# A change to a kernel

A Trainium2 kernel in raw Bass. Each change is traced through the code before it is run; then its result is given, and at the end why.

## The inputs

From the reference program:

~~~python
D_MODEL = 1024
BATCH = 1
SEQ = 256
DEPTH = 2
N_MIXERS = 2
SSM_EXPAND = 2
SSM_D_INNER = SSM_EXPAND * D_MODEL
SSM_HEADDIM = 64
SSM_N_HEADS = SSM_D_INNER // SSM_HEADDIM
SSM_N_GROUPS = 8
SSM_HEADS_PER_GROUP = SSM_N_HEADS // SSM_N_GROUPS
SSM_D_STATE = 128
SSM_CONV_K = 4
SSM_CHUNK = 128
SSM_CONV_DIM = SSM_D_INNER + 2 * SSM_N_GROUPS * SSM_D_STATE
SSM_IN_DIM = SSM_D_INNER + SSM_CONV_DIM + SSM_N_HEADS
ATTN_HEAD_DIM = 64
ATTN_N_HEADS = D_MODEL // (2 * ATTN_HEAD_DIM)
ATTN_V_DIM = 2 * ATTN_HEAD_DIM
ATTN_QKV_DIM = 3 * D_MODEL
ROT_DIM = ATTN_HEAD_DIM // 4
ROPE_THETA = 500000.0
Q_BLOCK = 128
MOE_GROUPS = 4
MOE_EXPERTS_PER_GROUP = 8
MOE_N_EXPERTS = MOE_GROUPS * MOE_EXPERTS_PER_GROUP
MOE_TOP_K = 2
MOE_D_FF = 512
MOE_BLOCK = 128
DEEPNORM_ALPHA = (2 * DEPTH) ** 0.25
DEEPNORM_BETA = (8 * DEPTH) ** -0.25
NORM_EPS = 1e-5
N_SSM_LAYERS = (DEPTH + N_MIXERS - 1) // N_MIXERS
N_ATTN_LAYERS = DEPTH // N_MIXERS
HEAD_DIM = 64
HEADS_MLA = 4
HEADS_DIL = 8
def setup_inputs(seed=0):
    out = dict(first_inputs(seed))
    for name, value in second_inputs(seed + 1).items():
        if name != "x":
            out[name + "_2"] = value
    return out
def setup_inputs(seed=0):
    import zlib
    import numpy as np
    out = dict(_drawn_inputs(seed))
    spreads = {}
    factors = {'ssm_d': 3.168,
     'attn_lam_k2': 3.386,
     'attn_subln_w': 3.959,
     'g_q_lat_2': 8.0,
     'g_kv_lat_2': 7.961,
     'conv_b_2': 4.396,
     'g_final_2': 2.778}
    for name, (base, spread) in spreads.items():
        noise = np.random.default_rng([zlib.crc32(name.encode()), seed]).standard_normal(out[name].shape)
        drawn = base * np.exp(spread * noise) if base else spread * noise
        out[name] = __import__('jax').numpy.asarray(drawn.astype(out[name].dtype))
    for name, factor in factors.items():
        out[name] = (out[name] * factor).astype(out[name].dtype)
    return out
~~~

## The kernel

This version passes the check below. Parts that the changes do not touch are left out, as marked.

~~~python
from contextlib import ExitStack
import concourse.bass as bass
from concourse import mybir
P = 128
SEQ, D = 256, 1024
TT = SEQ // P
KD = D // P
F32 = mybir.dt.float32
I32 = mybir.dt.int32
U32 = mybir.dt.uint32
ALU = mybir.AluOpType
ACT = mybir.ActivationFunctionType
# ... lines 13 to 19 left out
RSQRT_GUESS = float(0x5F3759DF)
NEG = -1e30
RING_SLOTS, CHUNK = 6, 4096
# ... lines 23 to 26 left out
NE, EG, NG, FF = 32, 8, 4, 512
CAP = 32
# ... lines 29 to 33 left out
C_ID, C_TRIU, C_STRIU, C_ONES, C_IOTA4 = 0, 128, 256, 384, 512
# ... lines 35 to 39 left out
        self.sem, self.base = ctx.enter_context(nc.semaphore(name)), 0
# ... lines 41 to 46 left out
        self.sem, self.eng, self.n, self.loop = ctx.enter_context(nc.semaphore(name)), eng, 0, None
# ... lines 48 to 56 left out
class Ring:
    def __init__(self, ctx, nc, buf):
        self.buf, self.chunks, self.issued, self.released = buf, [], 0, {}
        self.loaded = [ctx.enter_context(nc.semaphore(f"slot{s}_loaded")) for s in range(RING_SLOTS)]
# ... lines 61 to 70 left out
    def issue(self, sp, upto):
        for c in range(self.issued, min(upto, len(self.chunks))):
            if c >= RING_SLOTS:
                sp.wait_ge(*self.released[c - RING_SLOTS])
            sp.dma_start(self.dst(c, self.chunks[c].shape), self.chunks[c]).then_inc(self.loaded[c % RING_SLOTS], 16)
        self.issued = max(self.issued, min(upto, len(self.chunks)))
    def arrived(self, pe, c, turn=0):
        pe.wait_ge(self.loaded[c % RING_SLOTS], 16 * (c // RING_SLOTS + 1 + turn))
# ... lines 79 to 82 left out
def hybrid_stack(nc, t):
    out = t["out"]
    ctx = ExitStack()
    with ctx:
        def sb(name, cols, dt=F32):
            return ctx.enter_context(nc.sbuf_tensor(name, [P, cols], dt))
# ... lines 89 to 245 left out
        with nc.Block() as block:
            @block.sync
            def _(sp):
                sp.dma_start(h, t["x"][0].rearrange("(a p) n -> p a n", p=P)).then_inc(loaded_x.sem, 16)
                sp.dma_start(cst[:, :], t["constants"]).then_inc(loaded_x.sem, 16)
# ... lines 251 to 595 left out
        W4 = 4 * CAP
# ... lines 597 to 601 left out
        OVER = [{n: sem(f"over{layer}_" + n) for n in ("loaded", "shifted", "slots", "picked", "xg", "gateup", "silu", "hidden",
                                                       "turned", "hT", "down", "dest", "rows")} for layer in range(2)]
        ticked = [sem("ticked0"), sem("ticked1")]
        NECOL = NE + 2
        def moe(layer, lnp_g, lnp_b, router_norm_done=None):
# ... lines 607 to 611 left out
            xg = area(2920, 2, KD * CAP + 2)
            sg = area(3436, 2, 256)
            hid = area(3948, 2, 256)
            hT = area(4460, 2, 2, 2 * CAP)
            rows = area(4716, 2, 256)
            pos1 = area(5228, TT, NECOL)
# ... lines 618 to 625 left out
            cnt = area(5812, 2)
# ... lines 627 to 634 left out
            def step_slots(dve, s, v, prev, b, e, pos):
                if prev:
                    dve.wait_ge(s["picked"].sem, prev(s["picked"]))
                for tt in range(TT):
                    ins = nc.vector.tensor_scalar(slots[:, b, tt, :], cst[:, C_IOTA4:C_IOTA4 + W4],
                                                  pos[:, tt, bass.ds(e, 1)], None, ALU.is_equal)
                ins.then_inc(s["slots"].sem, 1)
            def step_pick(pe, s, v, prev, b, e):
# ... lines 643 to 645 left out
                for k in range(KD):
                    for tt in range(TT):
                        nc.tensor.matmul(ps[:, b, k * CAP:(k + 1) * CAP], h[:, tt, k * P:(k + 1) * P],
                                         slots[:, b, tt, 0:CAP], start=(tt == 0), stop=(tt == TT - 1))
                for tt in range(TT):
                    mm = nc.tensor.matmul(ps[:, b, KD * CAP:KD * CAP + 2], slots[:, b, tt, :],
# ... lines 652 to 654 left out
            def step_xg(act, s, v, prev, b):
# ... lines 656 to 659 left out
                nc.scalar.activation(xg[:, b, :], ps[:, b, 0:KD * CAP + 2], ACT.Copy).then_inc(s["xg"].sem, 1)
            def step_gateup(pe, s, v, prev, b, wg, wu):
# ... lines 662 to 664 left out
                for k in range(KD):
                    for j in range(4):
                        w = (wg, wu)[j // 2]
                        mm = nc.tensor.matmul(ps[j * CAP:(j + 1) * CAP, 2 + b, 0:256], xg[:, b, k * CAP:(k + 1) * CAP],
# ... lines 669 to 688 left out
                                          ident[64:128, 64:128], start=True, stop=True)
                mm.then_inc(s["turned"].sem, 1)
            def step_hT(dve, s, v, prev, b):
                dve.wait_ge(s["turned"].sem, v(s["turned"]))
                if prev:
                    dve.wait_ge(s["down"].sem, prev(s["down"]))
                nc.vector.tensor_copy(hT[:, b, :, :], ps[:, 4 + b, 0:128].rearrange("p (a b) -> p a b", a=2))\
                    .then_inc(s["hT"].sem, 1)
            def step_down(pe, s, v, prev, b, wd):
                pe.wait_ge(s["hT"].sem, v(s["hT"]))
                if prev:
                    pe.wait_ge(s["rows"].sem, prev(s["rows"]))
                for k in range(4):
                    for j in range(4):
                        mm = nc.tensor.matmul(ps[j * CAP:(j + 1) * CAP, 6 + b, 0:256],
                                              hT[:, b, k % 2, (k // 2) * CAP:(k // 2 + 1) * CAP],
                                              wd[:, k, j * 256:(j + 1) * 256], start=(k == 0), stop=(k == 3))
                mm.then_inc(s["down"].sem, 1)
            def step_dest(dve, s, v, prev, b, stored_before):
                dve.wait_ge(s["xg"].sem, v(s["xg"]))
                if prev:
                    dve.wait_ge(s["rows"].sem, prev(s["rows"]))
                if stored_before is not None:
                    dve.wait_ge(y_st[b].sem, stored_before)
                nc.vector.tensor_copy(wcol[:, b:b + 1], xg[:, b, KD * CAP + 1:KD * CAP + 2])
                nc.vector.tensor_tensor(dest[:, b:b + 1].bitcast(I32), xg[:, b, KD * CAP:KD * CAP + 1],
                                        cst[:, C_JCOL:C_JCOL + 1], ALU.add).then_inc(s["dest"].sem, 1)
            def step_rows(dve, s, v, b, stored_before):
                dve.wait_ge(s["down"].sem, v(s["down"]))
                dve.wait_ge(s["dest"].sem, v(s["dest"]))
                if stored_before is not None:
                    dve.wait_ge(y_st[b].sem, stored_before)
                nc.vector.tensor_scalar(rows[:, b, :], ps[:, 6 + b, 0:256], wcol[:, b:b + 1], None, ALU.mult)\
                    .then_inc(s["rows"].sem, 1)
            def step_store(pool, s, v, b, last_row, step):
                pool.wait_ge(s["dest"].sem, v(s["dest"]))
                pool.wait_ge(s["rows"].sem, v(s["rows"]))
                if not (isinstance(step, int) and step == 0):
                    pool.wait_ge(ticked[layer].sem, step)
                nc.gpsimd.tensor_tensor(tick, cst[0:1, 0:1], cst[0:1, 0:1], ALU.mult).then_inc(ticked[layer].sem, 1)
                nc.gpsimd.indirect_dma_start(moe_rows[layer], bass.IndirectOffsetOnAxis(
                    ap=dest[:, b:b + 1].bitcast(I32), axis=0), rows[:, b, :], None, bounds_check=last_row,
                    oob_is_err=False).then_inc(y_st[b].sem, 16)
            def pair_view(pair, b):
                e = 2 * pair + b
                v = lambda s: s.at(e + 1)
                prev = None if isinstance(pair, int) and pair == 0 else (lambda s: s.at(e - 1))
                before = None if prev is None else 16 * pair
                return e, v, prev, before
            def next_view(pair, b):
                return pair_view(pair, 1) if b == 0 else pair_view(pair + 1, 0)
            def over_view(z):
                return lambda s: s.at(z + 1)
            for e in (NE - 2, NE - 1):
                ring.release(first + 3 * e, m["gateup"], e + 1)
                ring.release(first + 3 * e + 1, m["gateup"], e + 1)
                ring.release(first + 3 * e + 2, m["down"], e + 1)
            wf = {b: [ring.rows8(first + 3 * b), ring.rows8(first + 3 * b + 1), ring.rows4(first + 3 * b + 2)]
                  for b in range(2)}
            with nc.Block() as block:
                @block.sync
                def _(sp):
                    sp.dma_start(wr[:, :, 0:NG], t["moe_w_group"][layer].rearrange("(k p) n -> p k n", p=P))\
                        .then_inc(router_loaded.sem, 16)
                    sp.dma_start(wr[:, :, NG:NG + NE], t["moe_w_expert"][layer].rearrange("(k p) n -> p k n", p=P))\
                        .then_inc(router_loaded.sem, 16)
                    sp_ln_params(sp, lnp, lnp_g, lnp_b)
                    with sp.Fori(1, NE // 2) as pair:
                        for b in range(2):
                            e = 2 * pair + b
                            for part, name in enumerate(("moe_w_gate", "moe_w_up", "moe_w_down")):
                                c = first + 3 * b + part
                                w = t[name][layer, bass.ds(e, 1)]
                                if part == 2:
                                    src, dst = w.rearrange("a (k p) n -> p (a k) n", p=P), ring.rows4(c)
                                else:
                                    src, dst = w.rearrange("a (k p) n -> p (a k) n", p=P), ring.rows8(c)
                                done = m["down"] if part == 2 else m["gateup"]
                                sp.wait_ge(done.sem, done.at(e - 1))
                                sp.dma_start(dst, src).then_inc(ring.loaded[c % RING_SLOTS], 16)
# ... lines 769 to 775 stand in the diff
                        with sp.Fori(1, SEQ // CAP) as r:
                            with sp.Fori(0, NE) as e:
                                z = (r - 1) * NE + e
                                sp.wait_ge(y_st[0].sem, 16 * (NE // 2) + 16 * z)
                                for part, name in enumerate(("moe_w_gate", "moe_w_up", "moe_w_down")):
                                    w = t[name][layer, bass.ds(e, 1)].rearrange("a (k p) n -> p (a k) n", p=P)
                                    dst = ring.rows4(first + part) if part == 2 else ring.rows8(first + part)
                                    sp.dma_start(dst, w).then_inc(o["loaded"].sem, 16)
                        sp.wait_ge(y_st[0].sem, 16 * (NE // 2) + 16 * (SEQ // CAP - 1) * NE)
                        sp.dma_start(cnt[0:1, 1:2], t["constants"][0:1, 0:1]).then_inc(o["loaded"].sem, 16)
                    for b in range(2):
                        sp.wait_ge(y_st[b].sem, 16 * (NE // 2))
                    for tt in range(TT):
                        sp.dma_start(pairs[:, tt, :, :].rearrange("p j d -> p (j d)"),
                                     moe_rows[layer][8 * P * tt:8 * P * (tt + 1), :].rearrange(
                                         "(p j) d -> p (j d)", p=P)).then_inc(pairs_loaded.sem, 16)
                    ring.issue(sp, first + 3 * NE + RING_SLOTS)
                @block.tensor
                def _(pe):
                    pe_turn(pe, h)
                    pe.wait_ge(router_loaded.sem, router_loaded.at(32))
                    pe.wait_ge(turned_copied.sem, turned_copied.at(4))
                    for tt in range(TT):
                        for k in range(KD):
                            mm = nc.tensor.matmul(ps[:, 4, tt * 36:(tt + 1) * 36], xT[:, k, tt * P:(tt + 1) * P],
                                                  wr[:, k, :], start=(k == 0), stop=(k == KD - 1))
                    mm.then_inc(route_pe.sem, 1)
                    pe.wait_ge(route_dve.sem, route_dve.at(5))
                    nc.tensor.matmul(ps[:, 5, 0:NE], striu, both[:, 0, :], start=True, stop=True)
                    nc.tensor.matmul(ps[:, 5, NE:2 * NE], striu, both[:, 1, :], start=True, stop=False)
                    nc.tensor.matmul(ps[:, 5, NE:2 * NE], ones, both[:, 0, :], start=False, stop=True)
                    nc.tensor.matmul(ps[:, 5, 64:64 + NE], ones, both[:, 0, :], start=True, stop=False)
                    nc.tensor.matmul(ps[:, 5, 64:64 + NE], ones, both[:, 1, :], start=False, stop=True)\
                        .then_inc(route_pe.sem, 1)
                    pe.wait_ge(route_dve.sem, route_dve.at(7))
                    def expert(pair, b):
                        e, v, prev, before = pair_view(pair, b)
                        for part in range(2):
                            ring.arrived(pe, first + 3 * b + part, pair)
                        step_gateup(pe, m, v, prev, b, wf[b][0], wf[b][1])
                        if not (isinstance(pair, int) and pair == NE // 2):
                            e1, v1, prev1, _ = next_view(pair, b)
                            step_pick(pe, m, v1, prev1, 1 - b, e1)
                        step_turn(pe, m, v, prev, b)
                        ring.arrived(pe, first + 3 * b + 2, pair)
                        step_down(pe, m, v, prev, b, wf[b][2])
                    step_pick(pe, m, lambda s: s.at(1), None, 0, 0)
                    expert(0, 0)
                    expert(0, 1)
                    with pe.Fori(1, NE // 2) as pair:
# ... lines 826 to 832 stand in the diff
                                v = over_view(z)
                                pe.wait_ge(o["loaded"].sem, 48 * (z + 1))
                                step_pick(pe, o, v, None, 0, e)
                                step_gateup(pe, o, v, None, 0, wf[0][0], wf[0][1])
                                step_turn(pe, o, v, None, 0)
                                step_down(pe, o, v, None, 0, wf[0][2])
                @block.scalar
                def _(act):
                    for tt in range(TT):
                        act.wait_ge(route_dve.sem, route_dve.at(1 + 2 * tt))
                        nc.scalar.activation(t8[:, tt, 0, 0:NG], lg[:, tt, 0:NG], ACT.Exp, bias=r1[:, tt, 1:2],
                                             accum_out=r1[:, tt, 2:3]).then_inc(route_act.sem, 1)
                        act.wait_ge(route_dve.sem, route_dve.at(2 + 2 * tt))
                        nc.scalar.activation(t8[:, tt, 1, :], esel[:, tt, :], ACT.Exp, bias=r1[:, tt, 4:5],
                                             accum_out=r1[:, tt, 5:6]).then_inc(route_act.sem, 1)
                    def expert(pair, b):
                        e, v, prev, before = pair_view(pair, b)
                        step_silu(act, m, v, prev, b)
                        e1, v1, prev1, _ = next_view(pair, b)
                        step_xg(act, m, v1, prev1, 1 - b)
                    step_xg(act, m, lambda s: s.at(1), None, 0)
                    expert(0, 0)
                    expert(0, 1)
                    with act.Fori(1, NE // 2) as pair:
                        expert(pair, 0)
# ... lines 858 to 864 stand in the diff
                                step_xg(act, o, v, None, 0)
                                step_silu(act, o, v, None, 0)
                @block.gpsimd
                def _(pool):
                    last_row = pool.to_reg(8 * SEQ - 1)
                    for b in range(2):
                        step_store(pool, m, pair_view(0, b)[1], b, last_row, b)
                    with pool.Fori(1, NE // 2) as pair:
                        for b in range(2):
# ... lines 874 to 880 stand in the diff
                @block.vector
                def _(dve):
                    dve_turn(dve, xT)
                    V(nc.vector.memset(t8, -1.0))
                    V(nc.vector.memset(pos1, 0.0))
                    V(nc.vector.memset(info.rearrange("p a b c -> p (a b c)"), 0.0))
                    dve.wait_ge(route_pe.sem, route_pe.at(1))
                    V(nc.vector.tensor_copy(lg, ps[:, 4, 0:72].rearrange("p (a b) -> p a b", a=TT)))
                    for tt in range(TT):
                        top, at = t8[:, tt, 2, :], t8[:, tt, 3, :].bitcast(U32)
                        ptop, pat = t8[:, tt, 4, :], t8[:, tt, 5, :].bitcast(U32)
                        c = [r1[:, tt, i:i + 1] for i in range(16)]
                        V(nc.vector.reduce_max(c[0], lg[:, tt, 0:NG], AX_X))
                        nc.vector.tensor_scalar(c[1], c[0], -1.0, None, ALU.mult).then_inc(route_dve.sem, 1)
                        dve.wait_ge(route_act.sem, route_act.at(2 * tt + 1))
                        V(nc.vector.reciprocal(c[3], c[2]))
                        V(nc.vector.tensor_scalar(t8[:, tt, 0, 0:NG], t8[:, tt, 0, 0:NG], c[3], None, ALU.mult))
                        V(nc.vector.max(top, t8[:, tt, 0, :]))
                        V(nc.vector.max_index(at, top, t8[:, tt, 0, :]))
                        V(nc.vector.tensor_copy(c[6], at[:, 0:1]))
                        V(nc.vector.tensor_scalar(c[7], c[6], 0.0, None, ALU.is_equal))
                        V(nc.vector.tensor_scalar(esel[:, tt, :], lg[:, tt, NG:NG + EG], c[7], None, ALU.mult))
                        for g in range(1, NG):
                            V(nc.vector.tensor_scalar(c[7], c[6], float(g), None, ALU.is_equal))
                            V(nc.vector.scalar_tensor_tensor(esel[:, tt, :], lg[:, tt, NG + g * EG:NG + (g + 1) * EG],
                                                             c[7], esel[:, tt, :], ALU.mult, ALU.add))
                        V(nc.vector.reduce_max(c[8], esel[:, tt, :], AX_X))
                        nc.vector.tensor_scalar(c[4], c[8], -1.0, None, ALU.mult).then_inc(route_dve.sem, 1)
                        dve.wait_ge(route_act.sem, route_act.at(2 * tt + 2))
                        V(nc.vector.reciprocal(c[9], c[5]))
                        V(nc.vector.tensor_scalar(t8[:, tt, 1, :], t8[:, tt, 1, :], c[9], None, ALU.mult))
                        V(nc.vector.max(ptop, t8[:, tt, 1, :]))
                        V(nc.vector.max_index(pat, ptop, t8[:, tt, 1, :]))
                        V(nc.vector.tensor_tensor(c[10], ptop[:, 0:1], ptop[:, 1:2], ALU.add))
                        V(nc.vector.reciprocal(c[11], c[10]))
                        V(nc.vector.tensor_tensor(c[11], c[11], top[:, 0:1], ALU.mult))
                        V(nc.vector.tensor_scalar(r1[:, tt, 12:14], ptop[:, 0:2], c[11], None, ALU.mult))
                        V(nc.vector.tensor_copy(r1[:, tt, 14:16], pat[:, 0:2]))
                        V(nc.vector.tensor_scalar(c[6], c[6], float(EG), None, ALU.mult))
                        V(nc.vector.tensor_scalar(r1[:, tt, 14:16], r1[:, tt, 14:16], c[6], None, ALU.add))
                        for j in range(2):
                            V(nc.vector.tensor_scalar(chosen[:, tt, j, :], cst[:, C_IOTA:C_IOTA + NE], c[14 + j], None,
                                                      ALU.is_equal))
                        V(nc.vector.tensor_tensor(both[:, tt, :], chosen[:, tt, 0, :], chosen[:, tt, 1, :], ALU.add))
                        V(nc.vector.tensor_scalar(info[:, tt, 0:NE, 1], chosen[:, tt, 0, :], c[12], None, ALU.mult))
                        V(nc.vector.scalar_tensor_tensor(info[:, tt, 0:NE, 1], chosen[:, tt, 1, :], c[13],
                                                         info[:, tt, 0:NE, 1], ALU.mult, ALU.add))
                        V(nc.vector.tensor_scalar(info[:, tt, 0:NE, 0], both[:, tt, :],
                                                  cst[:, C_TOK8 + tt:C_TOK8 + tt + 1], None, ALU.mult))
                        V(nc.vector.scalar_tensor_tensor(info[:, tt, 0:NE, 0], chosen[:, tt, 1, :], 4.0,
                                                         info[:, tt, 0:NE, 0], ALU.mult, ALU.add))
                    nc.vector.memset(cnt[:, 1:2], 0.0).then_inc(route_dve.sem, 1)
                    dve.wait_ge(route_pe.sem, route_pe.at(2))
                    for tt in range(TT):
                        V(nc.vector.scalar_tensor_tensor(pos1[:, tt, 0:NE], ps[:, 5, tt * NE:(tt + 1) * NE], 1.0,
                                                         both[:, tt, :], ALU.add, ALU.mult))
                    nc.vector.reduce_max(cnt[:, 0:1], ps[:, 5, 64:64 + NE], AX_X).then_inc(route_dve.sem, 1)
                    dve.wait_ge(route_dve.sem, route_dve.at(6))
                    nc.vector.tensor_copy(cnti[:, 0:1], cnt[:, 0:1]).then_inc(route_dve.sem, 1)
                    def expert(pair, b):
                        e, v, prev, before = pair_view(pair, b)
                        e1, v1, prev1, before1 = next_view(pair, b)
                        step_slots(dve, m, v1, prev1, 1 - b, e1, pos1)
                        step_hidden(dve, m, v, prev, b)
                        step_dest(dve, m, v1, prev1, 1 - b, before1)
                        step_hT(dve, m, v, prev, b)
                        step_rows(dve, m, v, b, before)
                    step_slots(dve, m, lambda s: s.at(1), None, 0, 0, pos1)
                    step_dest(dve, m, lambda s: s.at(1), None, 0, None)
                    expert(0, 0)
                    expert(0, 1)
                    with dve.Fori(1, NE // 2) as pair:
# ... lines 953 to 961 stand in the diff
                                v = over_view(z)
                                dve.wait_ge(o["loaded"].sem, 48 * (z + 1))
                                dve.wait_ge(o["shifted"].sem, r)
                                step_slots(dve, o, v, None, 0, e, pos1)
                                step_dest(dve, o, v, None, 0, None)
                                step_hidden(dve, o, v, None, 0)
                                step_hT(dve, o, v, None, 0)
                                step_rows(dve, o, v, 0, None)
                    dve.wait_ge(pairs_loaded.sem, pairs_loaded.at(32))
                    for tt in range(TT):
                        V(nc.vector.scalar_tensor_tensor(h[:, tt, :], h[:, tt, :], ALPHA, pairs[:, tt, 0, :],
                                                         ALU.mult, ALU.add))
                    for tt in range(TT):
                        V(nc.vector.tensor_tensor(h[:, tt, :], h[:, tt, :], pairs[:, tt, 1, :], ALU.add))
                    dve_layer_norm(dve, lnp)
            turn_done()
            for s, n in ((route_pe, 2), (route_act, 4), (route_dve, 7), (router_loaded, 32), (pairs_loaded, 32),
                         (ln_loaded, 32)):
                s.advance(n)
            for name, s in m.items():
                s.advance(NE + 1 if name in ("slots", "picked", "xg", "dest") else NE)
        moe(0, t["ln_ffn_g"][0], t["ln_ffn_b"][0])
        projected, projected_copied = sem("projected"), sem("projected_copied")
        jobs_turned, jobs_copied = sem("jobs_turned"), sem("jobs_copied")
        def pe_project(pe, chunks):
            for q, c in enumerate(chunks):
                n_cols = ring.chunks[c].shape[2]
                w = ring.rows8(c, n_cols)
                ring.arrived(pe, c)
                for tt in range(TT):
                    n = 2 * q + tt
                    if n >= 4:
                        pe.wait_ge(projected_copied.sem, projected_copied.at(n - 3))
                    for k in range(KD):
                        mm = nc.tensor.matmul(ps[:, n % 4, 0:n_cols], xT_att[:, k, tt * P:(tt + 1) * P], w[:, k, :],
                                              start=(k == 0), stop=(k == KD - 1))
                    mm.then_inc(projected.sem, 1)
        def act_project(act, chunks, dst):
            for q, c in enumerate(chunks):
                n_cols = ring.chunks[c].shape[2]
                for tt in range(TT):
                    n = 2 * q + tt
                    act.wait_ge(projected.sem, projected.at(n + 1))
                    nc.scalar.activation(dst[:, tt, q * 512:q * 512 + n_cols], ps[:, n % 4, 0:n_cols], ACT.Copy)\
                        .then_inc(projected_copied.sem, 1)
        def release_projected(chunks):
            for q, c in enumerate(chunks):
                ring.release(c, projected, 2 * q + 2)
        def project_done(chunks):
            projected.advance(2 * len(chunks))
            projected_copied.advance(2 * len(chunks))
        def pe_jobs(pe, jobs, first=0):
            for m, (blocks, dst, gain) in enumerate(jobs, first):
                if m >= 4:
                    pe.wait_ge(jobs_copied.sem, jobs_copied.at(m - 3))
                n_rows = blocks[0].shape[1]
                for i, src in enumerate(blocks):
                    mm = nc.tensor.transpose(ps[0:n_rows, m % 4, i * P:(i + 1) * P], src, ident)
                mm.then_inc(jobs_turned.sem, 1)
        def dve_jobs(dve, jobs, first=0):
            for m, (blocks, dst, gain) in enumerate(jobs, first):
                dve.wait_ge(jobs_turned.sem, jobs_turned.at(m + 1))
                src = ps[0:blocks[0].shape[1], m % 4, 0:len(blocks) * P]
                if len(dst.shape) == 3:
                    src = src.rearrange("p (a b) -> p a b", a=dst.shape[1])
                if gain is None:
                    ins = nc.vector.tensor_copy(dst, src)
                else:
                    ins = nc.vector.tensor_scalar(dst, src, gain, None, ALU.mult)
                ins.then_inc(jobs_copied.sem, 1)
        def jobs_done(n):
            jobs_turned.advance(n)
            jobs_copied.advance(n)
        def rope(x, heads, half, cos, sin, tmp):
            r1, r2 = x[:, :, 0:half], x[:, :, half:2 * half]
            c = cos.unsqueeze(1).to_broadcast([P, heads, half])
            s = sin.unsqueeze(1).to_broadcast([P, heads, half])
            t = [tmp[:, i * heads * half:(i + 1) * heads * half].rearrange("p (a b) -> p a b", a=heads)
                 for i in range(4)]
            nc.vector.tensor_tensor(t[0], r1, c, ALU.mult)
# ... lines 1042 to 1583 left out
                            if n >= 4:
                                pe.wait_ge(up_summed.sem, up_summed.at(n - 3))
                            for k in range(KD):
                                mm = nc.tensor.matmul(ps[:, n % 4, 0:SEQ], w[:, k, k4 * P:(k4 + 1) * P], xT_mlp[:, k, :],
                                                      start=(k == 0), stop=(k == KD - 1))
                            mm.then_inc(up_ready.sem, 1)
                    pe.wait_ge(up_done.sem, up_done.at(FT2))
                    pe_sum_chunks(pe, c_dn2[l], lambda k, tt: gT[:, k, tt * P:(tt + 1) * P])
                @block.scalar
                def _(act):
                    act_squares(act, junk_mlp)
                    def begin(n):
                        act.wait_ge(up_ready.sem, up_ready.at(n + 1))
                        wait_acc_free(act, n)
                        nc.scalar.activation(acc2[:, n % 2, :], ps[:, n % 4, 0:SEQ], ACT.Identity,
                                             bias=bias2[:, n:n + 1], scale=taps2[2][:, n:n + 1])\
                            .then_inc(up_begun.sem, 1)
                    for n in range(HALF_UP):
                        begin(n)
                        if 1 <= n <= FT2:
                            act.wait_ge(up_summed.sem, up_summed.at(n))
                            nc.scalar.activation(gT[:, n - 1, :], acc2[:, (n - 1) % 2, :], ACT.Silu)\
                                .then_inc(gate_done.sem, 1)
                @block.gpsimd
                def _(pool):
                    for n in range(FT2):
                        pool.wait_ge(gate_done.sem, gate_done.at(n + 1))
                        pool.wait_ge(up_summed.sem, up_summed.at(FT2 + n + 1))
                        nc.gpsimd.tensor_tensor(gT[:, n, :], gT[:, n, :], acc2[:, (FT2 + n) % 2, :], ALU.mult)\
                            .then_inc(up_done.sem, 1)
                @block.vector
                def _(dve):
                    dve_scale(dve, tn_mlp)
                    dve_turn_scaled(dve, xT_mlp, g_mlp)
                    for n in range(HALF_UP):
                        dve.wait_ge(up_begun.sem, up_begun.at(n + 1))
                        for j in (1, 0):
                            acc = acc2[:, n % 2, 2 - j:SEQ]
                            ins = nc.vector.scalar_tensor_tensor(acc, ps[:, n % 4, 0:SEQ - 2 + j],
                                                                 taps2[j][:, n:n + 1], acc, ALU.mult, ALU.add)
                            if j:
                                V(ins)
                        ins.then_inc(up_summed.sem, 1)
                    dve.wait_ge(summed.sem, summed.at(6))
                    for tt in range(TT):
                        for half in range(2):
                            hs = h[:, tt, half * 512:(half + 1) * 512]
                            ins = nc.vector.tensor_tensor(hs, hs, ps[:, 4 + 2 * tt + half, :], ALU.add)
                    V(ins)
            turn_done()
            for s, n in ((squared, 1), (scaled, 1), (up_ready, HALF_UP), (up_begun, HALF_UP), (up_summed, HALF_UP),
                         (gate_done, FT2), (up_done, FT2), (summed, 6)):
                s.advance(n)
        for l in range(2):
            attention_layer(l)
            mlp_layer(l)
        g_final = area(0, D)
        result = area(2048, TT, D)
        with nc.Block() as block:
            @block.sync
            def _(sp):
                sp.dma_start(g_final, t["g_final_2"].partition_broadcast(P)).then_inc(final_loaded.sem, 16)
                sp.wait_ge(final_done.sem, 1)
                sp.dma_start(out[0].rearrange("(a p) n -> p a n", p=P), result).then_inc(final_stored.sem, 16)
                sp.wait_ge(final_stored.sem, 16)
            @block.scalar
            def _(act):
                act_squares(act, junk_mlp)
            @block.vector
            def _(dve):
                dve_scale(dve, result)
                dve.wait_ge(scaled.sem, scaled.at(1))
                dve.wait_ge(final_loaded.sem, 16)
                nc.vector.tensor_tensor(result, result, g_final.unsqueeze(1).to_broadcast([P, TT, D]), ALU.mult)\
                    .then_inc(final_done.sem, 1)
def shape_constants():
    import numpy as np
    c = np.zeros((P, C_ALL), np.float32)
    i, j = np.arange(P)[:, None], np.arange(P)[None, :]
    c[:, C_ID:C_ID + P] = i == j
# ... lines 1664 to 1670 stand in the diff
        c[:, C_TOK8 + tt] = 8 * (P * tt + np.arange(P)) - 4 * 1024
    c[:, C_INVF:C_INVF + 8] = np.float32(500000.0) ** (-np.arange(0, 16, 2, dtype=np.float32) / np.float32(16))
    c[:, C_CAUS0:C_CAUS0 + P] = np.where(j <= i, 0, NEG)
    k = np.arange(SEQ)[None, :]
    for tt, col, n in ((0, C_MUL0, P), (1, C_MUL1, SEQ)):
        q = P * tt + i
        dist = q - k[:, :n]
        c[:, col:col + n] = (dist >= 0) * ((dist <= 128) * 1.0 + (dist % 4 == 0) + (dist % 16 == 0))
    c[:, C_WIN1:C_WIN1 + SEQ] = np.where(c[:, C_MUL1:C_MUL1 + SEQ] > 0, 0, NEG)
    c[:, C_CAUS1:C_CAUS1 + SEQ] = np.where(k <= P + i, 0, NEG)
    col = C_ROPE
    for tt in range(TT):
        for dim in (32, 16, 8):
            inv = np.float32(500000.0) ** (-np.arange(0, dim, 2, dtype=np.float32) / np.float32(dim))
            ang = (P * tt + np.arange(P, dtype=np.float32))[:, None] * inv[None, :].astype(np.float32)
            for table in (np.cos(ang), np.sin(ang)):
                c[:, col:col + dim // 2] = table
                col += dim // 2
    return c
_INS = ["x", "positions", "ln_mix_g", "ln_mix_b", "ln_ffn_g", "ln_ffn_b", "ssm_w_in", "ssm_conv_w", "ssm_conv_b",
        "ssm_dt_bias", "ssm_a_log", "ssm_d", "ssm_norm_w", "ssm_w_out", "attn_w_qkv", "attn_lam_q1", "attn_lam_k1",
        "attn_lam_q2", "attn_lam_k2", "attn_subln_w", "attn_w_o", "moe_w_group", "moe_w_expert", "moe_w_gate",
        "moe_w_up", "moe_w_down", "g_attn_2", "w_in_2", "g_q_lat_2", "w_uq_2", "g_kv_lat_2", "w_ukv_2", "w_o_2",
        "g_ffn_2", "w_up_2", "conv_w_2", "conv_b_2", "w_down_2", "g_final_2"]
def kernel(**inputs):
    import numpy as _np
    import concourse.bacc as _bacc
    from concourse import mybir as _mybir
    from concourse.bass_utils import run_bass_kernel_spmd as _run
    nc = _bacc.Bacc("TRN2", target_bir_lowering=False, num_devices=1)
    arrays, tensors = {}, {}
    for name in _INS + ["constants"]:
        a = shape_constants() if name == "constants" else _np.ascontiguousarray(inputs[name])
        arrays[f"in_{name}_dram"] = a
        tensors[name] = nc.dram_tensor(f"in_{name}_dram", a.shape, _mybir.dt.from_np(a.dtype),
                                       kind="ExternalInput").ap()
    tensors["out"] = nc.dram_tensor("out_0_dram", (1, SEQ, D), F32, kind="ExternalOutput").ap()
    hybrid_stack(nc, tensors)
    r = _run(nc, [arrays], core_ids=[0])
    return r.results[0]["out_0_dram"]
~~~

## The check

Each version is built for the chip and then run in the instruction-level simulator with its race detector on. The run must end, and the outputs must be finite and agree with the reference within bounds. A version can fail by a data race, a semaphore race, a deadlock, NaN or inf, wrong values, a read of memory that it has not written, or a refusal by the build. The simulator fills memory that was never written with NaN and refuses most reads of bytes that still belong to an earlier tile. The race detector takes semaphore waits and drains, with what follows from them, as order. Queue order serves between TensorE's matmuls and transposes, except in the row-tile case below; on another engine it does not order a compute instruction's write after an earlier compute instruction's read, whatever the distance. It also counts as data races, when nothing orders them, two engines on one PSUM bank and 32-partition quadrant, reads included; two matmuls from different row tiles of one tiling mode into one bank and quadrant; and two Pool instructions in which different Q7 cores both read or both write the same 16 partitions, the cores being counted from each operand's start partition. A wait on an engine's compute instruction covers its earlier compute instructions. Most reads of SBUF or PSUM bytes last written under another tensor's name are refused, padding included.

## Change 1, to the kernel above

~~~diff
--- before.py
+++ after.py
@@ -769,7 +769,7 @@
                     ring.issued = first + 3 * NE
                     sp.wait_ge(route_dve.sem, route_dve.at(7))
                     crowded = sp.value_load(cnti[0:1, 0:1], min_val=0, max_val=SEQ)
-                    with sp.If(crowded > CAP):
+                    with sp.If(crowded > 16):
                         for part in range(3):
                             done = m["down"] if part == 2 else m["gateup"]
                             sp.wait_ge(done.sem, done.at(NE))
@@ -826,7 +826,7 @@
                         expert(pair, 0)
                         expert(pair, 1)
                     crowded = pe.value_load(cnti[0:1, 0:1], min_val=0, max_val=SEQ)
-                    with pe.If(crowded > CAP):
+                    with pe.If(crowded > 16):
                         with pe.Fori(1, SEQ // CAP) as r:
                             with pe.Fori(0, NE) as e:
                                 z = (r - 1) * NE + e
@@ -858,7 +858,7 @@
                         expert(pair, 1)
                     act.wait_ge(route_dve.sem, route_dve.at(7))
                     crowded = act.value_load(cnti[0:1, 0:1], min_val=0, max_val=SEQ)
-                    with act.If(crowded > CAP):
+                    with act.If(crowded > 16):
                         with act.Fori(1, SEQ // CAP) as r:
                             with act.Fori(0, NE) as e:
                                 v = over_view((r - 1) * NE + e)
@@ -874,7 +874,7 @@
                             step_store(pool, m, pair_view(pair, b)[1], b, last_row, 2 * pair + b)
                     pool.wait_ge(route_dve.sem, route_dve.at(7))
                     crowded = pool.value_load(cnti[0:1, 0:1], min_val=0, max_val=SEQ)
-                    with pool.If(crowded > CAP):
+                    with pool.If(crowded > 16):
                         with pool.Fori(1, SEQ // CAP) as r:
                             with pool.Fori(0, NE) as e:
                                 step_store(pool, o, over_view((r - 1) * NE + e), 0, last_row, r * NE + e)
@@ -953,9 +953,9 @@
                         expert(pair, 0)
                         expert(pair, 1)
                     crowded = dve.value_load(cnti[0:1, 0:1], min_val=0, max_val=SEQ)
-                    with dve.If(crowded > CAP):
+                    with dve.If(crowded > 16):
                         with dve.Fori(1, SEQ // CAP) as r:
-                            nc.vector.tensor_scalar(pos1[:, :, 0:NE], pos1[:, :, 0:NE], -float(CAP), None, ALU.add)\
+                            nc.vector.tensor_scalar(pos1[:, :, 0:NE], pos1[:, :, 0:NE], -16.0, None, ALU.add)\
                                 .then_inc(o["shifted"].sem, 1)
                             with dve.Fori(0, NE) as e:
                                 z = (r - 1) * NE + e
@@ -1664,7 +1664,7 @@
     c[:, C_TRIU:C_TRIU + P] = i <= j
     c[:, C_STRIU:C_STRIU + P] = i < j
     c[:, C_ONES:C_ONES + P] = 1
-    c[:, C_IOTA4:C_IOTA4 + P] = j % CAP + 1
+    c[:, C_IOTA4:C_IOTA4 + P] = np.where(j % CAP < 16, j % CAP + 1, -999)
     c[:, C_IOTA:C_IOTA + NE] = np.arange(NE)
     c[:, C_JCOL] = 4 * 1024 + np.arange(P) // CAP
     for tt in range(TT):
~~~

### Trace

**1. Hunks in order.**
- SP, PE, ACT, Pool and DVE guards: `crowded > CAP` (32) becomes `crowded > 16`. Each opens the overflow loops, which use semaphores `o[...]`, `y_st[0]` and `ticked[layer]`, the b=0 halves of slots, xg, sg, hid, hT, rows, dest and wcol, and banks 0, 2, 4 and 6.
- DVE shift: pos1 columns 0:32 get -16.0 per round instead of -32.
- `shape_constants`: C_IOTA4 columns become `j % 32 + 1` for `j % 32 < 16`, else -999. It stays 128 wide.

**2. Do all engines take the same branch?** All five load `cnti[0:1, 0:1]`, whose write raises route_dve to 7. SP, ACT and Pool wait for at(7) directly before the load, and PE waits for at(7) earlier. DVE has no direct wait, but its load follows `step_rows`, which waits on m["down"]. PE raised that after its own at(7) wait. All five guards carry the same literal, so no engine is left alone in the loop.

**3. Do the windows tile the positions?** pos1 is (earlier tokens + 1) for a chosen token and 0 otherwise. The main pass matches 1..16. Round 1 subtracts 16 and matches old 17..32; round 4 matches 65..80; round 7 matches 113..128. No position is taken twice and none up to 128 is missed. With the old constant 1..32 and a shift of 16, rows would repeat; the -999 entries prevent that.

**4. Can -999 match?** Unchosen entries are 0, then -16, ..., -112. Chosen entries lie between 1-112 and 256. The padding columns 32 and 33 stay 0 from `memset(pos1, 0.0)`. None equals -999, so the upper half of each 32-slot block is all zero.

**5. What do empty slots do?** Their xg columns are sums of zero products, finite and written by the matmul. Info is 0, so dest = 4096 + p//32, above last_row = 2047, and `oob_is_err=False` drops it. A real slot gives 8·token - 4096 + 4·j + 4096 + p//32, at most 8·255+4+3 = 2047. The one constant feeds both `slots[..., 0:CAP]` and the 128-wide info pick, so row and destination agree.

**6. Is 128 enough?** The old rounds reached 256, so generality shrinks. There are 256 tokens × 2 choices over 32 experts, a mean of 16. The setup factors shown scale no router weight. Over 128 would need half of all tokens on one expert. That is unlikely, though the router distribution is not printed. A maximum above 16 is nearly certain, so the overflow body runs and has to be sound itself.

**7. Overflow counts, first trip (r=1, e=0, z=0).** SP waits y_st[0] ≥ 256, which is 16 main stores at 16 each. Three DMAs bring o["loaded"] to 48. PE and DVE wait for 48; DVE also waits shifted ≥ 1, incremented just before. DVE raises slots to 1, PE picked, ACT xg, DVE dest. PE gateup, ACT silu, DVE hidden, PE turned, DVE hT, PE down and DVE rows follow. Pool waits ticked ≥ 32, and the main pass made 32 ticks. The store lifts y_st[0] to 272.

**8. Does program order deadlock?** DVE issues slots, dest, hidden, hT, rows. PE issues pick, gateup, turn, down. ACT issues xg, silu. dest needs only xg, which needs picked; hidden then needs silu. Every producer stands ahead of its consumer. Some step wait lines are left out.

**9. Middle and last trips.** For r=4, e=5, z=101: SP waits 256+1616 = 1872, loaded reaches 48·102 = 4896, and Pool waits ticked 133 = 32+101. For r=7, e=31, z=223: SP waits 3824, loaded is 10752, ticked is 255. The final SP wait is 256+16·7·32 = 3840, exactly 240 stores. The counts still use SEQ//CAP = 8 throughout; no bound was changed on one engine only.

**10. Reuse with prev=None.** Could z+1 overwrite data of z? SP issues z+1 weights only after store z has its full 16. The Trainium skill's DMA page says the data has landed only at the full increment. Store z waited on rows and dest, rows waited on down, and that chain covers the pick, xg, silu, hidden and hT accesses. PE and DVE start z+1 on o["loaded"] 48(z+2), so slots, xg, banks 0, 2, 4, 6 and rows are ordered. ACT is reached through picked.

**11. Entry from the main pass.** The lookahead for e=32 writes slots[0], xg[0] and dest[0]. DVE's `step_dest` waits for xg 33, which covers pick 33 and slots 33. It also waits y_st[0] for the old dest reader. The WAW on wcol[0] and dest[0] follows DVE's wait for down 32: PE had waited on hT 32, issued after dest 33. pos1's shift writes after the slots reads, ordered by xg 33; between rounds the down wait in `step_rows` orders it. The weight slots of `first` to `first + 2` are protected by gateup and down at(32).

**12. Shift read after write.** `dve.wait_ge(o["shifted"].sem, r)` stands before `step_slots`, so pos1 is not read stale. The shift's own input was last written a round earlier and its completion was awaited.

**13. Semaphore race?** o["loaded"] receives three DMAs for one target, with all 48 needed. The next increments follow store z, after both waiters passed. y_st[0] takes one store at a time inside the loop.

**14. Exit.** The pairs load follows y_st[0] ≥ 3840 and y_st[1] ≥ 256, so every overflow row is in. `ring.issue` comes afterwards, so new weights do not cut into wf[0]. The last `cnt[0:1, 1:2]` DMA raises loaded to 10768 and no printed line waits for it. Whether a later area reuses those bytes unordered is decided in left-out lines; this residual risk counts only if the original data never entered the branch.

**15. Forecast.** The threshold, shift and constant fit together, and unused slots are discarded. The riskiest new access is the repeated use of the b=0 buffers without prev waits; SP's `sp.wait_ge(y_st[0].sem, 16 * (NE // 2) + 16 * z)` closes it. Remaining doubts are the unawaited cnt DMA, run length over 224 extra experts, and an expert above 128 tokens. A pass is expected.

Verdict before the run: it passes the check (chance of passing: 77 in 100).

### Result

The version failed with a semaphore race.

~~~text
SemaphoreRace: The program ends on core 0 but no engine of the core is ordered after these semaphore increments. Wait for each on core 0 before the program ends (a plain Pool drain also waits for Pool's own DMAs):
  semaphore $163 over0_loaded: SP (I-2200) (incremented it to 10768)
  semaphore $176 over1_loaded: SP (I-4501) (incremented it to 10768)
~~~

## Trying a fix

Step 14 found it: the `cnt[0:1, 1:2]` DMA lifts over0_loaded and over1_loaded to 10768, above the last waited 10752. `moe` serves both layers, so one SP wait for 10768 behind that DMA, inside the branch, repairs both.

~~~diff
--- before.py
+++ after.py
@@ -784,4 +784,5 @@
                         sp.wait_ge(y_st[0].sem, 16 * (NE // 2) + 16 * (SEQ // CAP - 1) * NE)
                         sp.dma_start(cnt[0:1, 1:2], t["constants"][0:1, 0:1]).then_inc(o["loaded"].sem, 16)
+                        sp.wait_ge(o["loaded"].sem, 48 * (SEQ // CAP - 1) * NE + 16)
                     for b in range(2):
                         sp.wait_ge(y_st[b].sem, 16 * (NE // 2))
~~~

The new wait asks for 48 * 7 * 32 + 16 = 10768, exactly the final count, so SP is ordered after the last increment in each layer and cannot wait for more than arrives. It depends only on a DMA that SP has already issued, so it adds no deadlock. The branch not taken is untouched. A wrong value or another fault that the semaphore message hid remains possible, but the windows and the store counts agree. Chance of passing: 88 in 100.

The patched version passed the check.

The run confirms that SP's wait for 10768 leaves neither layer's `o["loaded"]` unawaited and that the overflow body then passes; the patched version was not run on a chip. It cures the fault and keeps the whole change. It gives up SP going on to the `pairs` loads while the `cnt` DMA is in flight. Deleting that DMA would probably serve too, since no printed line reads `cnt[0:1, 1:2]` after it; left-out lines could read it.

## Why change 1 failed

The rule comes from the message: when the program ends, some engine must be ordered after every DMA's semaphore increment. The DMA line also stands in the passing kernel. There `crowded > CAP` protected it: that kernel passed, so its branch was evidently not entered on these inputs.

Harm on a chip is unclear. The Trainium skill's DMA page gives a DMA only its full completion increment as an order. Unawaited, a late 4-byte write could hit a later user of those bytes if nothing else orders that user behind it. No printed line reads them as `cnt[:, 1:2]`, and other users may stand in left-out lines.

The trace in hindsight. Step 14 reached the place and stated "no printed line waits for it", then set it aside as a question of whether a later area reuses the bytes. It treated an unawaited DMA as harmful only through its data. The increment itself lacked a waiter.

Step 14's own condition, "counts only if the original data never entered the branch", was also answerable. An unawaited increment inside the branch and a passing kernel fit together only if the maximum is at most 32. Step 6 had already called a maximum above 16 nearly certain.

Step 13 closed the semaphore question with "receives three DMAs for one target" and "The next increments follow store z". It left out the `cnt` DMA after the loops, for which no wait stood. The other counts, 1872, 4896, 133, 3824, 255 and 240 stores, recount correctly. The 128-token limit of step 6 remains in the patched version and did not show.

To carry over. When a change makes a formerly skipped branch run, compare each semaphore's final value in it with the largest value anyone waits for. Where the final value is higher and the last increment is a DMA's, look for any other order after it; `ticked[layer]`, which a compute instruction raises, ends at 256 with no printed wait above 255, and the patched version passes. Under this checker, a DMA's increment that no engine is ordered after when the program ends fails, even if the DMA's data is never read.
